# A change to a kernel

A Trainium2 kernel in raw Bass. Each change is traced through the code before it is run; then its result is given, and at the end why.

## The inputs

From the reference program:

~~~python
D_MODEL = 1024
BATCH = 1
SEQ = 1024
DEPTH = 1
CHUNK = 64
QUERY_BLOCK = 128
FOX_HEAD_DIM = 64
N_FOX_HEADS = (D_MODEL // 2) // FOX_HEAD_DIM
D_FOX = N_FOX_HEADS * FOX_HEAD_DIM
GDN_HEAD_DIM = 128
N_GDN_HEADS = (D_MODEL // 2) // GDN_HEAD_DIM
D_GDN = N_GDN_HEADS * GDN_HEAD_DIM
D_MIX = D_FOX + D_GDN
CONV_K = 4
D_FF = 4 * D_MODEL
EPS = 1e-6
PROJ_SIZES = (D_FOX, D_FOX, D_FOX, N_FOX_HEADS, D_GDN, D_GDN, D_GDN, N_GDN_HEADS, N_GDN_HEADS, D_GDN)
D_PROJ = sum(PROJ_SIZES)
kernel_name = "fox_gdn_hymba_sandwich_block"
_drawn_inputs = setup_inputs
def setup_inputs(seed: int = 0) -> dict:
    key = jax.random.key(seed)
    ks = jax.random.split(key, 16)
    f32 = jnp.float32
    def gain(k, n):
        return 1.0 + 0.1 * jax.random.normal(k, (n,), f32)
    x = jax.random.normal(ks[0], (BATCH, SEQ, D_MODEL), f32)
    pre_mix_norm = gain(ks[1], D_MODEL)
    w_in = jax.random.normal(ks[2], (D_MODEL, D_PROJ), f32) * D_MODEL ** -0.5
    fox_f_bias = 3.0 + 0.5 * jax.random.normal(ks[3], (N_FOX_HEADS,), f32)
    fox_out_norm = gain(ks[4], FOX_HEAD_DIM)
    gdn_conv_w = jax.random.normal(ks[5], (CONV_K, 3 * D_GDN), f32) * CONV_K ** -0.5
    gdn_a_log = jnp.log(jax.random.uniform(ks[6], (N_GDN_HEADS,), f32, 1.0, 16.0))
    dt = jnp.exp(jax.random.uniform(ks[7], (N_GDN_HEADS,), f32, np.log(1e-3), np.log(1e-1)))
    gdn_dt_bias = dt + jnp.log(-jnp.expm1(-dt))
    gdn_out_norm = gain(ks[8], GDN_HEAD_DIM)
    w_out = jax.random.normal(ks[9], (D_MIX, D_MODEL), f32) * D_MIX ** -0.5
    post_mix_norm = gain(ks[10], D_MODEL)
    pre_mlp_norm = gain(ks[11], D_MODEL)
    w_up = jax.random.normal(ks[12], (D_MODEL, D_FF), f32) * D_MODEL ** -0.5
    w_down = jax.random.normal(ks[13], (D_FF, D_MODEL), f32) * D_FF ** -0.5
    post_mlp_norm = gain(ks[14], D_MODEL)
    return {"x": x, "pre_mix_norm": pre_mix_norm, "w_in": w_in, "fox_f_bias": fox_f_bias,
            "fox_out_norm": fox_out_norm, "gdn_conv_w": gdn_conv_w, "gdn_a_log": gdn_a_log,
            "gdn_dt_bias": gdn_dt_bias, "gdn_out_norm": gdn_out_norm, "w_out": w_out,
            "post_mix_norm": post_mix_norm, "pre_mlp_norm": pre_mlp_norm, "w_up": w_up,
            "w_down": w_down, "post_mlp_norm": post_mlp_norm}
def setup_inputs(seed=0):
    import zlib
    import numpy as np
    out = dict(_drawn_inputs(seed))
    spreads = {}
    factors = {}
    for name, (base, spread) in spreads.items():
        noise = np.random.default_rng([zlib.crc32(name.encode()), seed]).standard_normal(out[name].shape)
        drawn = base * np.exp(spread * noise) if base else spread * noise
        out[name] = __import__('jax').numpy.asarray(drawn.astype(out[name].dtype))
    for name, factor in factors.items():
        out[name] = (out[name] * factor).astype(out[name].dtype)
    return out
~~~

## The kernel

This version passes the check below. Parts that the changes do not touch are left out, as marked.

~~~python
from contextlib import ExitStack
import concourse.bass as bass
from concourse import mybir
F32 = mybir.dt.float32
F32R = mybir.dt.float32r
BF16 = mybir.dt.bfloat16
ALU = mybir.AluOpType
ACT = mybir.ActivationFunctionType
AX_X = mybir.AxisListType.X
P = 128
SEQ = 1024
D = 1024
KT = D // P
NT = SEQ // P
HALF = SEQ // 2
D_FF = 4 * D
FT = D_FF // P
CHUNK = 64
NCHUNK = SEQ // CHUNK
FOX_HEADS, FOX_DIM = 8, 64
GDN_HEADS, GDN_DIM = 4, 128
D_GDN = GDN_HEADS * GDN_DIM
D_FOX = FOX_HEADS * FOX_DIM
TAPS = 4
EPS = 1e-6
# ... lines 26 to 28 left out
GQ = FF + FOX_HEADS
# ... lines 30 to 32 left out
GZ = GA + GDN_HEADS
BLOCKS = (FV, GZ, GQ, GK, GV, FQ, FK)
NB = len(BLOCKS)
# ... lines 36 to 51 stand in the diff
    ("TX", 1, 2), ("XR", 1, 2), ("TX", 0, 4), ("XR", 0, 4), ("X", 1, 3), ("X", 0, 5),
    ("TX", 1, 3), ("XR", 1, 3), ("XR", 0, 5), ("X", 1, 4), ("W", 0, 0), ("U", 0, 0),
    ("TX", 1, 4), ("XR", 1, 4), ("X", 1, 5), ("XR", 1, 5), ("W", 1, 0), ("U", 1, 0),
# ... lines 55 to 60 left out
def with_projection(fills):
    steps = len(PREP_UNITS) * KT
    out, step, due = [], 0, []
# ... lines 64 to 96 left out
FILLS = [s for s in PREP_FILLS if s[0] not in ("gl", "decay")]
FILL = numbered(FILLS)
ACT_READS = ("fv", "z", "knT", "qnT", "qdT", "kbT", "X", "W")
DVE_READS = ("k", "q", "v", "N", "A", "M0", "TX", "XR", "U")
_act, _dve, _pool = [], [], []
for _s in PREP_FILLS:
    _w, _g, _l = _s
    if _w in ("k", "q"):
        _act.append(("square", _w, _g))
        _dve += [("mean", _w, _g), _s]
        _pool.append(("power", _w, _g))
# ... lines 108 to 121 stand in the diff
        _pool += [("level", _g, 0), ("R0", _g)]
    if _w == "M0":
        _pool.append(("level", _g, 1))
    if _w == "X" and _l < LEVELS - 1:
        _pool.append(("level", _g, _l + 1))
ACT_PREP, DVE_PREP, POOL_PREP = numbered(_act), numbered(_dve), numbered(_pool)
NFILL, NA, ND, NP_ = len(FILLS), len(_act), len(_dve), len(_pool)
FOX_TILES = [(hh, qb) for hh in range(2) for qb in range(NT)]
FOX_CHUNKS = [(i, c) for i, (_, qb) in enumerate(FOX_TILES) for c in range(qb // 4 + 1)]
FOX_CHUNK = {c: n for n, c in enumerate(FOX_CHUNKS)}
# ... lines 132 to 137 stand in the diff
def slot_of(b):
    return b % 2
def block_before_in_slot(g, b):
# ... lines 141 to 146 left out
def wide(ap, n):
    return ap.unsqueeze(2).to_broadcast([ap.shape[0], ap.shape[1], n])
def stacked(ap, n):
    return ap.unsqueeze(1).to_broadcast([ap.shape[0], n, ap.shape[1]])
def build(nc, x, pre_mix_norm, w_in, fox_f_bias, fox_out_norm, gdn_conv_w, gdn_a_log,
# ... lines 152 to 158 left out
    with ExitStack() as ctx:
        def sem(name):
            return ctx.enter_context(nc.semaphore(name))
        def held(scope, name, shape, dt=F32):
            return scope.enter_context(nc.sbuf_tensor(name, shape, dt))
# ... lines 164 to 172 left out
        big_hi = big.enter_context(nc.sbuf_tensor("big_hi", [P, KT, SEQ], F32R, side="right"))
# ... lines 174 to 176 left out
        mix = ExitStack()
# ... lines 178 to 182 left out
        c_raw = held(mix, "c_raw", [P, 4, SEQ])
# ... lines 184 to 186 left out
        minus_half = held(mix, "minus_half", [P, 16])
        gates_all = held(mix, "gates_all", [P, 4, GDN_HEADS, NT])
        conv_all = held(mix, "conv_all", [P, TAPS * 3 * GDN_HEADS])
        fox_norm_row = held(mix, "fox_norm_row", [P, FOX_DIM])
        gdn_norm_row = held(mix, "gdn_norm_row", [P, GDN_DIM])
# ... lines 192 to 210 left out
        gemm_read = sem("gemm_read")
# ... lines 212 to 216 left out
        gates_ready = sem("gates_ready")
        taps_ready = sem("taps_ready")
        conv_step = sem("conv_step")
        silu_done = sem("silu_done")
        head_gates = sem("head_gates")
        head_taps = sem("head_taps")
        g_row_loaded = sem("g_row_loaded")
        cum_row_loaded = sem("cum_row_loaded")
        filled = sem("filled")
        act_prep = sem("act_prep")
        dve_prep = sem("dve_prep")
        pool_prep = sem("pool_prep")
# ... lines 229 to 235 left out
        o_read = sem("o_read")
# ... lines 237 to 239 left out
        q_ready = sem("q_ready")
        fox_scored = sem("fox_scored")
        fox_max = sem("fox_max")
# ... lines 243 to 247 left out
        fox_pv = sem("fox_pv")
        fox_inv = sem("fox_inv")
        fox_read = sem("fox_read")
# ... lines 251 to 256 stand in the diff
        x_n = [held(first, f"x_n{s}", [P, D]) for s in range(2)]
        x_sq = held(first, "x_sq", [P, D])
        x_ss = held(first, "x_ss", [P, NT])
# ... lines 260 to 263 left out
        keep = held(first, "keep", [P, SEQ])
# ... lines 265 to 273 left out
        cum_row = held(mix, "cum_row", [P, SEQ])
        decay = held(mix, "decay", [P, NT, P])
        v_tok = held(mix, "v_tok", [P, NT, P])
        z_tok = held(mix, "z_tok", [P, NT, P])
        kn = held(mix, "kn", [P, 4, P])
        qn = held(mix, "qn", [P, 4, P])
        kd = held(mix, "kd", [P, NT, P])
        kbg = held(mix, "kbg", [P, 2, 4, P])
        vb = held(mix, "vb", [P, 2, 4, P])
        knT = held(mix, "knT", [P, 4, P])
        qnT = held(mix, "qnT", [P, 4, P])
        kbT = held(mix, "kbT", [P, 4, P])
        qdT = held(mix, "qdT", [P, NT, P])
# ... lines 287 to 290 left out
        xb = held(mix, "xb", [P, 2, 4, P])
# ... lines 292 to 296 left out
        probs = [m.rearrange("p g t d -> p (g t d)") for m in (n_low[:, :, :, :], n_lev[:, :, :, :])]
        probs_t = [held(mix, f"probs_t{s}", [P, 4, P]) for s in range(2)]
        fox_out = held(mix, "fox_out", [P, NT, 2, FOX_DIM])
        g_head = held(mix, "g_head", [P, 4, NT])
        g_last = held(mix, "g_last", [P, NCHUNK])
        sums = held(mix, "sums", [P, 2, 4])
        means = held(mix, "means", [P, 2, 4])
        powers = held(mix, "powers", [P, 2, 4])
        row_max = held(mix, "row_max", [P, 2])
# ... lines 306 to 311 stand in the diff
        u_all = xb[:, :, :, :].rearrange("p g t d -> p (g t) d")
        w_all = t_inv[:, :, :, :].rearrange("p g t d -> p (g t) d")
        PARAM_LOADS = 10
        GATE_ROWS_DONE = 7
        def turned_gates(row):
# ... lines 317 to 322 stand in the diff
            return bank(f).rearrange("p (t d) -> p t d", t=4)
        def first_stage_over(eng):
            eng.wait_ge(x_lo, NT)
            eng.wait_ge(gates_ready, 5)
# ... lines 327 to 329 left out
        h2_hi = held(late, "h2_hi", [P, KT, SEQ], F32R)
# ... lines 331 to 392 left out
        def _(sp):
# ... lines 394 to 412 left out
            def load_block(jn, b, first_col):
# ... lines 414 to 418 left out
                sp.dma_start(w_raw[s][:, :, :], w_in_k[:, :, bass.ds(first_col + BLOCKS[b], P)]).then_inc(w_loaded[s], 16)
# ... lines 420 to 426 left out
            sp.wait_ge(gate_dve, GATE_ROWS_DONE)
            sp.dma_start(gate_dram[0:FOX_HEADS, :], gate_rows[ROW_CUM:ROW_CUM + FOX_HEADS, :]).then_inc(stored, 16)
# ... lines 429 to 444 stand in the diff
                    sp.dma_start(w_raw[slot_of(c)][:, :, :], w_out_k[:, :, c * P:(c + 1) * P]).then_inc(w_loaded[slot_of(c)], 16)
# ... lines 446 to 461 stand in the diff
                head(j, True)
            head(GDN_HEADS - 1, False)
            head_loop_over(sp)
            for t in range(NT):
# ... lines 466 to 469 left out
                if t == 0:
                    sp.dma_start(post_mix_row[:, :], post_mix_norm.rearrange("(a d) -> a d", a=1).to_broadcast([P, D])).then_inc(late_loaded, 16)
# ... lines 472 to 478 left out
            def load_down(h, f, s):
                row = sp.snap(f * P)
# ... lines 481 to 507 left out
        def _(act):
# ... lines 509 to 557 left out
            for n in range(2):
                act.wait_ge(gemm_done, n + 1)
                nc.scalar.activation(gate_y[:, n * HALF:(n + 1) * HALF], gemm_ps[:, n * HALF:(n + 1) * HALF], ACT.Identity,
                                     bias=row_bias[:, :]).then_inc(gemm_read, 1)
# ... lines 562 to 587 left out
            def head(j, with_gemm):
                for step in PREP:
                    what, g, lev = step
                    if what in ("out", "split"):
                        ahead, u = PREP_UNITS[g] if g < len(PREP_UNITS) else (1, SCAN_UNITS[0])
                        if what == "out" and (with_gemm or not ahead):
                            unit(u, j + ahead)
                        elif what == "split" and (with_gemm or not ahead):
                            split_hi(j + ahead, u // 2)
                        elif what == "out":
# ... lines 598 to 612 stand in the diff
                        dst = {"fv": v_tok[:, 4 * g:4 * g + 4, :], "z": z_tok[:, 4 * g:4 * g + 4, :],
# ... lines 614 to 619 stand in the diff
                def p_chunk(i, c):
                    n = FOX_CHUNK[(i, c)]
                    if n % 2 == 1:
                        return
                    nb = min(4, FOX_TILES[i][1] + 1 - 4 * c)
# ... lines 625 to 629 left out
                def queries_hi(i):
                    hh, qb = FOX_TILES[i]
                    if i >= 2:
# ... lines 633 to 642 stand in the diff
                        nk = (FOX_TILES[i][1] + 1) * P
                        act.wait_ge(fox_neg_max, j * NFT + i + 1)
                        nc.scalar.activation(probs[i % 2][:, 0:nk], probs[i % 2][:, 0:nk], ACT.Exp, bias=neg_max[:, i % 2:i % 2 + 1],
                                             accum_out=row_sum[:, i:i + 1]).then_inc(fox_exp, 1)
                        rows, (g, tt) = slice(64 * (i % 2), 64 * (i % 2) + 64), divmod(i // 2, 4)
                        act.wait_ge(scan_o, j * NCHUNK + i + 1)
                        nc.scalar.activation(xb[rows, g, tt, :], scan_b[rows, 0:P], ACT.Copy).then_inc(o_read, 1)
                    if i >= 1 and FOX_TILES[i - 1][1] >= 4:
                        p_chunk(i - 1, 1)
                    if with_gemm and i in SCAN_SPLITS:
                        split_hi(j + 1, SCAN_SPLITS[i])
                    if with_gemm and i in SCAN_OUTS:
# ... lines 655 to 664 stand in the diff
                g = gemm_block(GDN_HEADS, c)
                act.wait_ge(w_loaded[slot_of(c)], loads_before(GDN_HEADS, c) * 16)
                act.wait_ge(gemm_done, 2 * gemm_block(GDN_HEADS, 0))
# ... lines 668 to 737 left out
        def _(dve):
# ... lines 739 to 747 left out
            def unit(u, jn, first_tap=0, last_tap=TAPS - 1):
                b, n = u // 2, u % 2
                if b == NB - 1:
                    cols = slice(n * HALF, (n + 1) * HALF)
                    for hh in range(2):
                        hr, other = head_rows(hh), head_rows(1 - hh)
                        dve.wait_ge(k_hi_ready, (jn * 4 + 2 * n) + hh + 1)
                        step = nc.vector.tensor_tensor(k_split[hh][other, cols], gemm_ps[hr, cols], k_split[hh][hr, cols].bitcast(F32), ALU.subtract)
# ... lines 756 to 759 left out
                kind = CONV_BLOCKS.index(b)
                done = (jn * 6 + 2 * kind + n) * TAPS
# ... lines 762 to 771 left out
            def x_lo_part(t):
                dve.wait_ge(x_hi, t + 1)
                cols = slice(t * P, (t + 1) * P)
                nc.vector.tensor_tensor(big_lo[:, :, cols], banks(2 + 2 * (t % 2), 2).rearrange("p (k m) -> p k m", k=KT),
                                        big_hi[:, :, cols].bitcast(F32), ALU.subtract).then_inc(x_lo, 1)
            for t in range(NT):
# ... lines 778 to 786 left out
                nc.vector.scalar_tensor_tensor(out=x_n[t % 2][:, :], in0=x_in[t % 4][:, :], scalar=x_rs[:, t:t + 1], in1=pre_row[:, :],
                                               op0=ALU.mult, op1=ALU.mult).then_inc(x_normed, 1)
            x_lo_part(NT - 1)
            dve.wait_ge(w_hi_ready, 1)
            nc.vector.tensor_tensor(w_lo[0][:, :, :], w_raw[0][:, :, :], w_hi[0][:, :, :].bitcast(F32), ALU.subtract).then_inc(w_lo_ready, 1)
            split_lo(0, 0)
# ... lines 793 to 798 stand in the diff
            r_rows = slice(ROW_REST, ROW_REST + GDN_HEADS)
            dve.wait_ge(gate_act, 5)
            dve.wait_ge(gate_pool, 1)
            nc.vector.scalar_tensor_tensor(out=gate_in[fox_rows, :], in0=gate_y[fox_rows, :], scalar=0.0, in1=gate_u[fox_rows, :],
                                           op0=ALU.min, op1=ALU.subtract, reverse1=True).then_inc(gate_dve, 1)
            nc.vector.scalar_tensor_tensor(out=gate_in[g_rows, :], in0=gate_y[g_rows, :], scalar=0.0, in1=gate_u[g_rows, :],
                                           op0=ALU.max, op1=ALU.add).then_inc(gate_dve, 1)
            dve.wait_ge(gate_dve, 2)
            nc.vector.tensor_scalar(gate_in[g_rows, :], gate_in[g_rows, :], row_a[g_rows, 1:2], -1.0, ALU.mult, ALU.mult).then_inc(gate_dve, 1)
            dve.wait_ge(gate_dve, 3)
            nc.vector.tensor_tensor_scan(gate_rows[:, :], keep[:, :], gate_in[:, :], 0.0, ALU.mult, ALU.add).then_inc(gate_dve, 1)
# ... lines 810 to 813 left out
            nc.vector.tensor_tensor(gate_rows[r_rows, :].rearrange("p (n c) -> p n c", c=CHUNK),
                                    by_chunk[:, :, CHUNK - 1:CHUNK].to_broadcast([GDN_HEADS, NCHUNK, CHUNK]), by_chunk,
                                    ALU.subtract).then_inc(gate_dve, 1)
            dve.wait_ge(gate_turned, 1)
            nc.vector.tensor_copy(conv_all[:, :], fox_t[:, 0:TAPS * 3 * GDN_HEADS]).then_inc(gates_ready, 1)
            dve.wait_ge(gates_ready, 1)
            head_taps_copy(0)
            def split_and_unit(u, jn):
                if u % 2 == 0:
                    split_lo(jn, u // 2 + 1)
                unit(u, jn)
# ... lines 825 to 832 stand in the diff
            def head(j, with_gemm):
                base = j * ND + 1
                nc.vector.tensor_copy(g_head[:, :, :], gates_all[:, :, bass.ds(j, 1), :].rearrange("p k h t -> p k (h t)")).then_inc(head_gates, 1)
                if with_gemm:
                    dve.wait_ge(conv_step, j * 6 * TAPS + 6 * TAPS)
                    head_taps_copy(j + 1)
                dve.wait_ge(head_gates, j + 1)
                for step in PREP:
# ... lines 841 to 853 left out
                    four = slice(4 * g, 4 * g + 4)
# ... lines 855 to 874 left out
                    elif what == "TX":
                        nc.vector.tensor_tensor(t_inv[:, g, :, :], t_inv[:, g, :, :], src, ALU.subtract).then_inc(dve_prep, 1)
                    elif what == "XR":
                        nc.vector.tensor_tensor(r_inv[:, g, :, :], r_inv[:, g, :, :], src, ALU.subtract).then_inc(dve_prep, 1)
                    elif what == "U":
                        nc.vector.tensor_copy(xb[:, g, :, :], src).then_inc(dve_prep, 1)
                def p_chunk(i, c):
# ... lines 882 to 884 left out
                    nb = min(4, FOX_TILES[i][1] + 1 - 4 * c)
                    dve.wait_ge(fox_turned, j * NFC + n + 1)
# ... lines 887 to 892 stand in the diff
                        rows, (g, tt) = slice(64 * (i % 2), 64 * (i % 2) + 64), divmod(i // 2, 4)
                        dve.wait_ge(scan_v, j * NCHUNK + i + 1)
                        nc.vector.tensor_tensor(v_new[rows, :], xb[rows, g, tt, :], scan_a[rows, 0:P], ALU.subtract).then_inc(v_new_ready, 1)
                        nk = (FOX_TILES[i][1] + 1) * P
                        dve.wait_ge(fox_scored, j * NFT + i + 1)
                        if i == 0 or i == NT:
                            dve.wait_ge(cum_row_loaded, j * 32 + 16 * (i // NT + 1))
                        if i >= 2:
                            dve.wait_ge(fox_pv, j * NFC + FOX_CHUNK[(i - 2, FOX_TILES[i - 2][1] // 4)] + 1)
                        nc.vector.memset(wait_holder[:, :], 0.0)
                        nc.vector.tensor_tensor_reduce(out=probs[i % 2][:, 0:nk], in0=fox_s[:, 0:nk], in1=cum_row[:, 0:nk], scale=1.0,
                                                       scalar=LOWEST, op0=ALU.add, op1=ALU.max,
                                                       accum_out=row_max[:, i % 2:i % 2 + 1]).then_inc(fox_max, 1)
# ... lines 906 to 908 left out
                        nc.vector.scalar_tensor_tensor(out=state[:, :], in0=state[:, :], scalar=g_last[:, i:i + 1], in1=scan_a[:, P:2 * P],
                                                       op0=ALU.mult, op1=ALU.add).then_inc(state_ready, 1)
                    if i >= 1:
                        hh, qb = FOX_TILES[i - 1]
                        p_chunk(i - 1, 0)
                        if qb >= 4:
                            p_chunk(i - 1, 1)
                        dve.wait_ge(fox_exp, j * NFT + i)
                        nc.vector.reciprocal(row_inv[:, i - 1:i], row_sum[:, i - 1:i]).then_inc(fox_inv, 1)
                        if i == 1:
                            dve.wait_ge(stored, j * 32 + 32)
# ... lines 920 to 947 stand in the diff
                dve.wait_ge(w_lo_ready, g)
                cols = slice(c * P, (c + 1) * P)
                nc.vector.tensor_tensor(big_lo[:, :, cols], w_raw[slot_of(c)][:, :, :], big_hi[:, :, cols].bitcast(F32), ALU.subtract).then_inc(w_lo_ready, 1)
# ... lines 951 to 954 left out
            def m_lo_part(t):
                dve.wait_ge(m_hi_ready, t + 1)
                nc.vector.tensor_tensor(m_lo[t % 2][:, :, :], fox_s.rearrange("p (k m) -> p k m", k=KT), m_hi[t % 2][:, :, :].bitcast(F32),
                                        ALU.subtract).then_inc(m_lo_ready, 1)
            def h2_lo_part(t):
                dve.wait_ge(h2_hi_ready, t + 1)
                cols = slice(t * P, (t + 1) * P)
# ... lines 962 to 1033 left out
        def _(pool):
# ... lines 1035 to 1041 left out
            for t in range(NT):
                pool.wait_ge(x_mean, t + 1)
                nc.gpsimd.tensor_tensor(x_rs[:, t:t + 1], x_ms[:, t:t + 1], minus_half[:, 0:1], ALU.pow).then_inc(x_power, 1)
            first_stage_over(pool)
            def head(j, with_gemm):
                base = j * NP_
                pool.wait_ge(head_gates, j + 1)
                for step in PREP:
                    what, g, lev = step
                    four = slice(4 * g, 4 * g + 4)
                    if what in ("k", "q"):
                        side = 0 if what == "k" else 1
                        pool.wait_ge(dve_prep, j * ND + 1 + DVE_PREP[("mean", what, g)])
# ... lines 1055 to 1071 stand in the diff
                    elif what == "N":
                        pool.wait_ge(dve_prep, j * ND + 1 + DVE_PREP[step])
                        level(j, g, 0)
                        pool.wait_ge(pool_prep, base + POOL_PREP[("level", g, 0)])
                        nc.gpsimd.tensor_tensor(r_inv[:, g, :, :], stacked(ident, 4), n_lev[:, g, :, :], ALU.subtract).then_inc(pool_prep, 1)
                    elif what == "M0":
                        pool.wait_ge(filled, j * NFILL + FILL[step])
                        pool.wait_ge(pool_prep, base + POOL_PREP[("R0", g)])
# ... lines 1080 to 1083 left out
                for i, (hh, qb) in enumerate(FOX_TILES):
                    hr = head_rows(hh)
                    pool.wait_ge(q_hi_ready, (j * NFT + i) * 2 + 2)
                    if i >= 2:
                        pool.wait_ge(fox_scored, j * NFT + i - 1)
                    nc.gpsimd.tensor_tensor(q_lo[i % 2][hr, :], q_fox[hr, qb * P:(qb + 1) * P], q_hi[i % 2][hr, :].bitcast(F32),
                                            ALU.subtract).then_inc(q_ready, 1)
                    if i - 1 in (SCAN_SPLITS if with_gemm else W_OUT_STEPS):
                        pool.wait_ge(q_ready, j * NFT + i + 1)
                    if with_gemm and i - 1 in SCAN_SPLITS:
# ... lines 1094 to 1102 stand in the diff
                g = gemm_block(jn, b)
                pool.wait_ge(w_hi_ready, g + 1)
                pool.wait_ge(w_lo_ready, g)
                nc.gpsimd.tensor_tensor(w_lo[slot_of(b)][:, :, :], w_raw[slot_of(b)][:, :, :], w_hi[slot_of(b)][:, :, :].bitcast(F32),
                                        ALU.subtract).then_inc(w_lo_ready, 1)
                pool.wait_ge(w_lo_ready, g + 1)
            def w_out_lo(c):
                g = gemm_block(GDN_HEADS, c)
                cols = slice(c * P, (c + 1) * P)
# ... lines 1112 to 1127 left out
        def _(pe):
            def unit_part(s, n, k):
# ... lines 1130 to 1134 left out
                last = nc.tensor.matmul(acc, w_lo[s][:, k, :], rhs_hi, start=False, stop=(k == KT - 1))
# ... lines 1136 to 1155 left out
            for t in range(NT):
# ... lines 1157 to 1159 left out
                for k in range(KT):
                    last = nc.tensor.transpose(banks(2 + 2 * (t % 2), 2)[:, k * P:(k + 1) * P], x_n[t % 2][:, k * P:(k + 1) * P], ident)
# ... lines 1162 to 1171 left out
            for t in range(NT):
                last = nc.tensor.transpose(banks(2, 2)[:, t * P:(t + 1) * P], gate_rows[:, t * P:(t + 1) * P], ident)
# ... lines 1174 to 1177 left out
            def four_products(f, lhs, rhs):
                for i in range(4):
                    last = nc.tensor.matmul(bank(f)[:, i * P:(i + 1) * P], lhs(i), rhs(i), start=True, stop=True)
                last.then_inc(filled, 1)
            def four_turned(f, src):
                for i in range(4):
                    last = nc.tensor.transpose(bank(f)[:, i * P:(i + 1) * P], src(i), ident)
                last.then_inc(filled, 1)
            def head(j, with_gemm):
                pe.wait_ge(fox_read, j * NFT + 1)
                def after_act(name):
                    pe.wait_ge(act_prep, j * NA + ACT_PREP[name])
                def after_dve(name):
                    pe.wait_ge(dve_prep, j * ND + 1 + DVE_PREP[name])
                def after_pool(name):
                    pe.wait_ge(pool_prep, j * NP_ + POOL_PREP[name])
                for step in PREP:
                    what, g, lev = step
                    if what == "part":
                        unit_index, k = divmod(g, KT)
                        ahead, u = PREP_UNITS[unit_index]
                        if with_gemm or not ahead:
                            part(u, j + ahead, k)
                        continue
                    if what in ("gl", "decay", "out", "split"):
                        continue
                    if step == ("z", 0, 0):
                        pe.wait_ge(silu_done, j + 1)
                    f = FILL[step] - 1
                    if f >= NFILL_BANKS:
                        old = FILLS[f - NFILL_BANKS]
                        (after_act if old[0] in ACT_READS else after_dve)(old)
                    tok = [slice((4 * g + i) * P, (4 * g + i + 1) * P) for i in range(4)]
                    if what == "fv":
                        four_turned(f, lambda i: v_fox[:, tok[i]])
                    elif what in ("z", "k", "q", "v"):
                        kind = {"z": CZ, "k": CK, "q": CQ, "v": CV}[what]
                        four_turned(f, lambda i: c_raw[:, kind, tok[i]])
                    elif what == "knT":
                        after_dve(("k", g, 0))
                        four_turned(f, lambda i: kn[:, i, :])
                    elif what == "qnT":
                        after_dve(("q", g, 0))
                        four_turned(f, lambda i: qn[:, i, :])
                    elif what == "qdT":
                        after_pool(("qd", g))
# ... lines 1224 to 1230 stand in the diff
                    elif what == "A":
                        four_products(f, lambda i: knT[:, i, :], lambda i: qnT[:, i, :])
                    elif what == "M0":
                        after_pool(("level", g, 0))
                        four_turned(f, lambda i: n_lev[:, g, i, :])
                    elif what == "X":
                        after_pool(("level", g, lev))
                        after_dve(("TX", g, lev - 1) if lev > 1 else ("M0", g, 0))
                        four_products(f, lambda i: n_lev[:, g, i, :], lambda i: t_inv[:, g, i, :])
                    elif what == "TX":
                        after_act(("X", g, lev))
                        if lev > 1:
                            after_dve(("XR", g, lev - 1))
                        four_products(f, lambda i: r_inv[:, g, i, :], lambda i: xb[:, g, i, :])
                    elif what == "XR":
                        after_act(("X", g, lev))
                        if lev > 1:
                            after_dve(("XR", g, lev - 1))
# ... lines 1249 to 1254 stand in the diff
                after_act(("W", 1, 0))
                after_dve(("U", 1, 0))
                def turn(i, c):
# ... lines 1258 to 1260 left out
                    for kb in range(4 * c, min(4 * c + 4, FOX_TILES[i][1] + 1)):
                        last = nc.tensor.transpose(fox_t[:, (kb - 4 * c) * P:(kb - 4 * c + 1) * P], probs[i % 2][:, kb * P:(kb + 1) * P], ident)
                    last.then_inc(fox_turned, 1)
                def times_v(i, c):
# ... lines 1265 to 1268 left out
                    for kb in range(4 * c, min(4 * c + 4, qb + 1)):
                        last = nc.tensor.matmul(fox_o[:, 0:FOX_DIM], probs_t[n % 2][:, kb - 4 * c, :], v_tok[:, kb, hh * FOX_DIM:(hh + 1) * FOX_DIM],
# ... lines 1271 to 1276 left out
                for i in range(NCHUNK + 1):
                    if i < NCHUNK:
# ... lines 1279 to 1286 left out
                        hh, qb = FOX_TILES[i]
# ... lines 1288 to 1321 left out
            def turn_mixed(t):
# ... lines 1323 to 1325 left out
                for k in range(KT):
                    last = nc.tensor.transpose(fox_s[:, k * P:(k + 1) * P], w_raw[t % 2][:, k, :], ident)
# ... lines 1328 to 1410 left out
    row, col = np.arange(P)[:, None], np.arange(P)[None, :]
# ... lines 1412 to 1422 left out
def kernel(**inputs):
# ... lines 1424 to 1431 left out
    for name, a in given.items():
        arrays[f"in_{name}_dram"] = a
        args.append(nc.dram_tensor(f"in_{name}_dram", a.shape, _mybir.dt.from_np(a.dtype), kind="ExternalInput").ap())
    for i, (shape, dtype) in enumerate(_OUTS):
        dt = _mybir.dt.from_np(_np.dtype(dtype))
        args.append(nc.dram_tensor(f"out_{i}_dram", shape, dt, kind="ExternalOutput").ap())
    args.append(nc.dram_tensor("mixed", (SEQ, P + D), F32, kind="Internal").ap())
    args.append(nc.dram_tensor("gate_dram", (FOX_HEADS + GDN_HEADS, SEQ), F32, kind="Internal").ap())
# ... lines 1440 to 1443 left out
~~~

## The check

Each version is built for the chip and then run in the instruction-level simulator with its race detector on. The run must end, and the outputs must be finite and agree with the reference within bounds. A version can fail by a data race, a semaphore race, a deadlock, NaN or inf, wrong values, a read of memory that it has not written, or a refusal by the build. The simulator fills memory that was never written with NaN and refuses most reads of bytes that still belong to an earlier tile.

## Change 1, to the kernel above

~~~diff
--- before.py
+++ after.py
@@ -36,16 +36,16 @@
 CONV_BLOCKS = (2, 3, 4)
 CQ, CK, CV, CZ = range(4)
 ROW_CUM, ROW_BETA, ROW_G, ROW_REST = 0, 32, 64, 96
-BETA, G_SUM, G_EXP, G_REST = range(4)
+BETA, MINUS_G, G_EXP, G_REST = range(4)
 IDENT, DECAY_MASK, LEVEL_MASK = 0, 1, 2
 N_CONST = 2 + LEVELS
 PREP_FILLS = [
-    ("gl", 0, 0), ("fv", 0, 0), ("fv", 1, 0), ("z", 0, 0), ("z", 1, 0),
-    ("k", 0, 0), ("q", 0, 0), ("v", 0, 0), ("v", 1, 0), ("decay", 0, 0),
-    ("knT", 0, 0), ("qnT", 0, 0),
-    ("qdT", 0, 0), ("kbT", 0, 0), ("N", 0, 0), ("A", 0, 0), ("k", 1, 0), ("q", 1, 0),
-    ("M0", 0, 0), ("knT", 1, 0), ("qnT", 1, 0), ("X", 0, 1),
-    ("TX", 0, 1), ("XR", 0, 1), ("qdT", 1, 0), ("kbT", 1, 0), ("N", 1, 0), ("A", 1, 0),
+    ("fv", 0, 0), ("fv", 1, 0),
+    ("k", 0, 0), ("q", 0, 0), ("z", 0, 0), ("z", 1, 0), ("v", 0, 0), ("v", 1, 0),
+    ("gl", 0, 0), ("decay", 0, 0),
+    ("knT", 0, 0), ("kbT", 0, 0), ("N", 0, 0), ("qnT", 0, 0), ("A", 0, 0), ("qdT", 0, 0),
+    ("M0", 0, 0), ("k", 1, 0), ("q", 1, 0), ("X", 0, 1), ("knT", 1, 0), ("kbT", 1, 0),
+    ("TX", 0, 1), ("XR", 0, 1), ("N", 1, 0), ("qnT", 1, 0), ("A", 1, 0), ("qdT", 1, 0),
     ("X", 0, 2),
     ("M0", 1, 0), ("TX", 0, 2), ("XR", 0, 2), ("X", 1, 1), ("X", 0, 3),
     ("TX", 1, 1), ("XR", 1, 1), ("TX", 0, 3), ("XR", 0, 3), ("X", 1, 2), ("X", 0, 4),
@@ -108,14 +108,16 @@
     elif _w == "gl":
         _act.append(_s)
     elif _w == "decay":
-        _pool += [("decay", 1), ("decay", 2)]
+        _pool.append(("decay", 0))
         _act.append(_s)
     elif _w in ACT_READS:
         _act.append(_s)
     elif _w in DVE_READS:
         _dve.append(_s)
     if _w == "knT":
-        _pool += [("kd", _g), ("kb", _g), ("kbg", _g)]
+        _pool += [("kb", _g), ("kd", _g)]
+    if _w == "kbT":
+        _pool.append(("kbg", _g))
     if _w == "qnT":
         _pool.append(("qd", _g))
     if _w == "N":
@@ -132,6 +134,8 @@
 NFT, NFC = len(FOX_TILES), len(FOX_CHUNKS)
 SCAN_OUTS = {(KT * n + KT - 1) // SCAN_STEP_PARTS: u for n, u in enumerate(SCAN_UNITS)}
 SCAN_SPLITS = {1: 3, 6: 4, 11: 5}
+Z_STEP = 4
+MEANS_STEP = 11
 W_OUT_STEPS = {2: 4, 4: 5, 9: 6, 11: 7}
 def gemm_block(jn, b):
     return 1 + NB * jn + b
@@ -251,6 +255,7 @@
         tail_square = sem("tail_square")
         tail_dve = sem("tail_dve")
         tail_power = sem("tail_power")
+        z_normed = sem("z_normed")
         mixed_ready = sem("mixed_ready")
         first = ExitStack()
         x_in = [held(first, f"x_in{s}", [P, D]) for s in range(4)]
@@ -306,6 +311,8 @@
         neg_max = held(mix, "neg_max", [P, 2])
         row_sum = held(mix, "row_sum", [P, NFT])
         row_inv = held(mix, "row_inv", [P, NFT])
+        sq_scratch = held(mix, "sq_scratch", [P, FOX_DIM])
+        sq_scratch2 = held(mix, "sq_scratch2", [P, GDN_DIM])
         tail_ss = held(mix, "tail_ss", [P, 16 + NT])
         tail_ms = held(mix, "tail_ms", [P, 16 + NT])
         tail_rs = tail_ms
@@ -317,6 +324,12 @@
             return banks(2, 2).rearrange("p (t r) -> p t r", r=P)[:, :, row:row + GDN_HEADS].rearrange("p t h -> p h t")
         def head_rows(hh):
             return slice(hh * FOX_DIM, (hh + 1) * FOX_DIM)
+        TAIL_HALF = NT + NT // 2
+        def tail_fox(hh):
+            return hh * TAIL_HALF
+        def tail_gdn(g):
+            return g * TAIL_HALF + NT
+        TAIL_SQUARES = (NT + NT // 2, NFT + NT)
         def bank(f):
             return fill_banks[f % NFILL_BANKS]
         def bank4(f):
@@ -429,16 +442,18 @@
             sp.dma_start(gate_dram[FOX_HEADS:FOX_HEADS + GDN_HEADS, :], gate_rows[ROW_G:ROW_G + GDN_HEADS, :]).then_inc(stored, 16)
             sp.wait_ge(stored, 32)
             first_stage_over(sp)
+            def load_g_row(row):
+                sp.dma_start(decay[:, :, :].rearrange("p t d -> p (t d)"),
+                             gate_dram[bass.ds(row, 1), :].to_broadcast([P, SEQ])).then_inc(g_row_loaded, 16)
+            def load_cum_row(row):
+                sp.dma_start(cum_row[:, :], gate_dram[bass.ds(row, 1), :].to_broadcast([P, SEQ])).then_inc(cum_row_loaded, 16)
+            load_g_row(FOX_HEADS)
+            load_cum_row(0)
             def head(j, with_gemm):
                 looped = not isinstance(j, int)
-                g_row = sp.snap(j + FOX_HEADS) if looped else j + FOX_HEADS
-                cum_rows = [sp.snap(j * 2 + hh) if looped else j * 2 + hh for hh in range(2)]
+                next_g_row = sp.snap(j + (FOX_HEADS + 1)) if looped else 0
+                cum_rows = [sp.snap(j * 2 + hh) if looped else j * 2 + hh for hh in (1, 2)]
                 mixed_cols = [j * P + P + c for c in (0, D_FOX)]
-                sp.wait_ge(dve_prep, j * ND + 1)
-                sp.dma_start(decay[:, :, :].rearrange("p t d -> p (t d)"),
-                             gate_dram[bass.ds(g_row, 1), :].to_broadcast([P, SEQ])).then_inc(g_row_loaded, 16)
-                sp.wait_ge(fox_max, j * NFT + 1)
-                sp.dma_start(cum_row[:, :], gate_dram[bass.ds(cum_rows[0], 1), :].to_broadcast([P, SEQ])).then_inc(cum_row_loaded, 16)
                 def load_w_out(c):
                     g = gemm_block(j + 1, c)
                     sp.wait_ge(w_lo_ready, block_before_in_slot(g, c) + 1)
@@ -446,16 +461,21 @@
                 for b in range(NB - 1 if with_gemm else KT - 2):
                     load_block(j + 1, b, j * P + P) if with_gemm else load_w_out(b)
                 sp.wait_ge(fox_max, j * NFT + 1 + NT)
-                sp.dma_start(cum_row[:, :], gate_dram[bass.ds(cum_rows[1], 1), :].to_broadcast([P, SEQ])).then_inc(cum_row_loaded, 16)
+                load_cum_row(cum_rows[0])
                 if with_gemm:
                     load_block(j + 1, NB - 1, j * P + P)
                 else:
                     for c in range(KT - 2, KT):
                         load_w_out(c)
-                sp.wait_ge(mixed_ready, j * 2 + 1)
+                if with_gemm:
+                    sp.wait_ge(dve_prep, (j + 1) * ND + 1)
+                    load_g_row(next_g_row)
+                    sp.wait_ge(fox_max, j * NFT + (NFT + 1))
+                    load_cum_row(cum_rows[1])
+                sp.wait_ge(mixed_ready, j * 2 + 2)
                 sp.dma_start(mixed[:, bass.ds(mixed_cols[0], P)].rearrange("(t p) c -> p t c", p=P),
                              fox_out[:, :, :, :].rearrange("p t h d -> p t (h d)")).then_inc(stored, 16)
-                sp.wait_ge(mixed_ready, j * 2 + 2)
+                sp.wait_ge(mixed_ready, j * 2 + 3)
                 sp.dma_start(mixed[:, bass.ds(mixed_cols[1], P)].rearrange("(t p) c -> p t c", p=P),
                              u_all).then_inc(stored, 16)
             with sp.Fori(0, GDN_HEADS - 1) as j:
@@ -598,15 +618,19 @@
                             w_out_hi(u)
                     elif what == "gl":
                         act.wait_ge(g_row_loaded, j * 16 + 16)
+                        act.wait_ge(fox_read, j * NFT + 1)
                         last = decay[:, :, :].rearrange("p t d -> p (t d)")[:, CHUNK - 1::CHUNK]
                         nc.scalar.activation(g_last[:, :], last, ACT.Exp).then_inc(act_prep, 1)
                     elif what == "decay":
-                        act.wait_ge(pool_prep, j * NP_ + POOL_PREP[("decay", 2)])
-                        nc.scalar.activation(decay[:, :, :], decay[:, :, :], ACT.Exp).then_inc(act_prep, 1)
+                        act.wait_ge(head_gates, j + 1)
+                        act.wait_ge(pool_prep, j * NP_ + POOL_PREP[("decay", 0)])
+                        for t in range(NT):
+                            last = nc.scalar.activation(decay[:, t, :], decay[:, t, :], ACT.Exp, bias=g_head[:, MINUS_G, t:t + 1])
+                        last.then_inc(act_prep, 1)
                     elif what in ("k", "q"):
                         act.wait_ge(filled, j * NFILL + FILL[step])
                         if what == "k" and g == 1:
-                            act.wait_ge(pool_prep, j * NP_ + POOL_PREP[("kbg", 0)])
+                            act.wait_ge(pool_prep, j * NP_ + POOL_PREP[("kd", 0)])
                         dst = kn if what == "k" else qn
                         nc.scalar.activation(dst[:, :, :], bank4(FILL[step] - 1), ACT.Square).then_inc(act_prep, 1)
                     elif what in ACT_READS:
@@ -614,6 +638,8 @@
                                "knT": knT[:, :, :], "qnT": qnT[:, :, :], "kbT": kbT[:, :, :],
                                "qdT": qdT[:, 4 * g:4 * g + 4, :], "X": xb[:, g, :, :], "W": t_inv[:, g, :, :]}[what]
                         act.wait_ge(filled, j * NFILL + FILL[step])
+                        if what == "z":
+                            act.wait_ge(mixed_ready, j * 2 + 1)
                         if what == "X" and lev == 1:
                             act.wait_ge(stored, j * 32 + 32)
                         nc.scalar.activation(dst, bank4(FILL[step] - 1), ACT.Copy).then_inc(act_prep, 1)
@@ -633,10 +659,24 @@
                         act.wait_ge(fox_scored, j * NFT + i - 1)
                     for rows in (head_rows(hh), head_rows(1 - hh)):
                         nc.scalar.activation(q_hi[i % 2][rows, :], q_fox[head_rows(hh), qb * P:(qb + 1) * P], ACT.Copy).then_inc(q_hi_ready, 1)
+                def fox_square(i):
+                    hh, qb = FOX_TILES[i]
+                    act.wait_ge(fox_read, j * NFT + i + 2)
+                    nc.scalar.activation(sq_scratch[:, 0:FOX_DIM], fox_out[:, qb, hh, :], ACT.Square,
+                                         accum_out=tail_ss[:, tail_fox(hh) + qb:tail_fox(hh) + qb + 1]).then_inc(tail_square, 1)
+                def gdn_square(t):
+                    g, tt = divmod(t, 4)
+                    act.wait_ge(o_read, j * NCHUNK + 2 * t + 2)
+                    nc.scalar.activation(sq_scratch2[:, :], xb[:, g, tt, :], ACT.Square,
+                                         accum_out=tail_ss[:, tail_gdn(g) + tt:tail_gdn(g) + tt + 1]).then_inc(tail_square, 1)
                 queries_hi(0)
                 for i in range(NCHUNK + 1):
                     if i + 1 < NCHUNK:
                         queries_hi(i + 1)
+                    if i >= 2:
+                        fox_square(i - 2)
+                        if i % 2 == 0:
+                            gdn_square(i // 2 - 1)
                     if i >= 1:
                         p_chunk(i - 1, 0)
                     if i < NCHUNK:
@@ -655,10 +695,7 @@
                         unit(SCAN_OUTS[i], j + 1)
                     if not with_gemm and i in W_OUT_STEPS:
                         w_out_hi(W_OUT_STEPS[i])
-                act.wait_ge(fox_read, j * NFT + NFT + 1)
-                nc.scalar.activation(probs[0][:, :], fox_out[:, :, :, :].rearrange("p t h d -> p (t h d)"), ACT.Square).then_inc(tail_square, 1)
-                act.wait_ge(o_read, j * NCHUNK + NCHUNK)
-                nc.scalar.activation(probs[1][:, :], u_all.rearrange("p t d -> p (t d)"), ACT.Square).then_inc(tail_square, 1)
+                fox_square(NFT - 1)
                 if with_gemm:
                     silu_all(j + 1)
             def w_out_hi(c):
@@ -793,6 +830,7 @@
             nc.vector.tensor_copy(ident_bf[:, :], ident).then_inc(dve_prep, 1)
             nc.vector.tensor_copy(causal_bf[:, :], causal[:, :]).then_inc(fox_max, 1)
             nc.vector.memset(taps_in[:, 0:TAPS - 1], 0.0).then_inc(fox_read, 1)
+            nc.vector.memset(wait_holder[:, :], 0.0).then_inc(mixed_ready, 1)
             fox_rows = slice(ROW_CUM, ROW_CUM + FOX_HEADS)
             g_rows = slice(ROW_G, ROW_G + GDN_HEADS)
             b_rows = slice(ROW_BETA, ROW_BETA + GDN_HEADS)
@@ -825,8 +863,8 @@
             for u in range(4):
                 split_and_unit(u, 0)
             dve.wait_ge(gate_turned, 2)
-            for kind, row in ((BETA, ROW_BETA), (G_SUM, ROW_G)):
-                nc.vector.tensor_copy(gates_all[:, kind, :, :], turned_gates(row)).then_inc(gates_ready, 1)
+            nc.vector.tensor_copy(gates_all[:, BETA, :, :], turned_gates(ROW_BETA)).then_inc(gates_ready, 1)
+            nc.vector.tensor_scalar(gates_all[:, MINUS_G, :, :], turned_gates(ROW_G), -1.0, None, ALU.mult).then_inc(gates_ready, 1)
             for u in range(4, 10):
                 split_and_unit(u, 0)
             first_stage_over(dve)
@@ -887,6 +925,23 @@
                     if n >= 2:
                         dve.wait_ge(fox_pv, j * NFC + n - 1)
                     nc.vector.tensor_copy(probs_t[1][:, 0:nb, :], fox_t[:, 0:nb * P].rearrange("p (t d) -> p t d", t=nb)).then_inc(pt_dve, 1)
+                def tail_means(h):
+                    f, g = slice(tail_fox(h), tail_fox(h) + NT), slice(tail_gdn(h), tail_gdn(h) + NT // 2)
+                    dve.wait_ge(tail_square, j * (NFT + NT) + TAIL_SQUARES[h])
+                    nc.vector.tensor_scalar(tail_ms[:, f], tail_ss[:, f], 1.0 / FOX_DIM, EPS, ALU.mult, ALU.add).then_inc(tail_dve, 1)
+                    nc.vector.tensor_scalar(tail_ms[:, g], tail_ss[:, g], 1.0 / GDN_DIM, EPS, ALU.mult, ALU.add).then_inc(tail_dve, 1)
+                def tail_norm(h):
+                    t0 = j * 10 + 6 * h
+                    fo, u, z = fox_out[:, :, h, :], xb[:, h, :, :], z_tok[:, 4 * h:4 * h + 4, :]
+                    dve.wait_ge(tail_power, j * 2 + h + 1)
+                    nc.vector.tensor_tensor(fo, fo, wide(tail_rs[:, tail_fox(h):tail_fox(h) + NT], FOX_DIM), ALU.mult).then_inc(tail_dve, 1)
+                    nc.vector.tensor_tensor(u, u, wide(tail_rs[:, tail_gdn(h):tail_gdn(h) + NT // 2], GDN_DIM), ALU.mult).then_inc(tail_dve, 1)
+                    dve.wait_ge(tail_dve, t0 + 3)
+                    done = mixed_ready if h == 1 else tail_dve
+                    nc.vector.tensor_tensor(fo, fo, stacked(fox_norm_row[:, :], NT), ALU.mult).then_inc(done, 1)
+                    dve.wait_ge(z_normed, j + 1)
+                    dve.wait_ge(tail_dve, t0 + 4)
+                    nc.vector.tensor_tensor(u, u, z, ALU.mult).then_inc(done, 1)
                 nc.vector.memset(state[:, :], 0.0).then_inc(state_ready, 1)
                 for i in range(NCHUNK + 1):
                     if i < NCHUNK:
@@ -920,28 +975,16 @@
                         dve.wait_ge(fox_inv, j * NFT + i)
                         dve.wait_ge(fox_pv, j * NFC + FOX_CHUNK[(i - 1, qb // 4)] + 1)
                         nc.vector.tensor_scalar(fox_out[:, qb, hh, :], fox_o[:, 0:FOX_DIM], row_inv[:, i - 1:i], None, ALU.mult).then_inc(fox_read, 1)
+                    if i == MEANS_STEP:
+                        tail_means(0)
+                    if i == MEANS_STEP + 1:
+                        tail_norm(0)
                     if with_gemm and i in SCAN_OUTS:
                         unit(SCAN_OUTS[i], j + 1, 0, 1)
                     if with_gemm and i - 1 in SCAN_OUTS:
                         unit(SCAN_OUTS[i - 1], j + 1, 2, 3)
-                t0 = j * 7
-                dve.wait_ge(tail_square, j * 2 + 1)
-                nc.vector.tensor_reduce(tail_ss[:, 0:16], probs[0][:, :].rearrange("p (a d) -> p a d", d=FOX_DIM), AX_X, ALU.add).then_inc(tail_dve, 1)
-                dve.wait_ge(tail_square, j * 2 + 2)
-                nc.vector.tensor_reduce(tail_ss[:, 16:16 + NT], probs[1][:, :].rearrange("p (a d) -> p a d", d=GDN_DIM), AX_X, ALU.add).then_inc(tail_dve, 1)
-                dve.wait_ge(tail_dve, t0 + 2)
-                nc.vector.tensor_scalar(tail_ms[:, 0:16], tail_ss[:, 0:16], 1.0 / FOX_DIM, EPS, ALU.mult, ALU.add).then_inc(tail_dve, 1)
-                nc.vector.tensor_scalar(tail_ms[:, 16:16 + NT], tail_ss[:, 16:16 + NT], 1.0 / GDN_DIM, EPS, ALU.mult, ALU.add).then_inc(tail_dve, 1)
-                dve.wait_ge(tail_power, j * 2 + 2)
-                fo = fox_out[:, :, :, :].rearrange("p t h d -> p (t h) d")
-                nc.vector.tensor_tensor(fo, fo, wide(tail_rs[:, 0:16], FOX_DIM), ALU.mult).then_inc(tail_dve, 1)
-                nc.vector.tensor_tensor(u_all, u_all, wide(tail_rs[:, 16:16 + NT], GDN_DIM), ALU.mult).then_inc(tail_dve, 1)
-                dve.wait_ge(tail_dve, t0 + 5)
-                nc.vector.tensor_tensor(fo, fo, stacked(fox_norm_row[:, :], 16), ALU.mult).then_inc(mixed_ready, 1)
-                dve.wait_ge(tail_dve, t0 + 6)
-                nc.vector.tensor_tensor(u_all, u_all, stacked(gdn_norm_row[:, :], NT), ALU.mult).then_inc(tail_dve, 1)
-                dve.wait_ge(tail_dve, t0 + 7)
-                nc.vector.tensor_tensor(u_all, u_all, z_tok[:, :, :], ALU.mult).then_inc(mixed_ready, 1)
+                tail_means(1)
+                tail_norm(1)
             def w_out_lo(c):
                 g = gemm_block(GDN_HEADS, c)
                 dve.wait_ge(w_hi_ready, g + 1)
@@ -1055,17 +1098,14 @@
                         nc.gpsimd.tensor_tensor(powers[:, side, :], means[:, side, :], minus_half[:, 0:4], ALU.pow).then_inc(pool_prep, 1)
                     elif what == "decay":
                         pool.wait_ge(act_prep, j * NA + ACT_PREP[("gl", 0, 0)])
-                        nc.gpsimd.tensor_tensor(decay[:, :, :], decay[:, :, :], wide(g_head[:, G_SUM, :], P), ALU.subtract).then_inc(pool_prep, 1)
-                        pool.wait_ge(pool_prep, base + POOL_PREP[("decay", 1)])
                         nc.gpsimd.tensor_tensor(decay[:, :, :], decay[:, :, :], stacked(const[:, DECAY_MASK, :], NT), ALU.add).then_inc(pool_prep, 1)
                     elif what == "knT":
                         pool.wait_ge(dve_prep, j * ND + 1 + DVE_PREP[("k", g, 0)])
+                        nc.gpsimd.tensor_tensor(kbg[:, g, :, :], kn[:, :, :], wide(g_head[:, BETA, four], P), ALU.mult).then_inc(pool_prep, 1)
                         nc.gpsimd.tensor_tensor(kd[:, four, :], kn[:, :, :], wide(g_head[:, G_REST, four], P), ALU.mult).then_inc(pool_prep, 1)
+                    elif what == "kbT":
                         pool.wait_ge(filled, j * NFILL + FILL[step])
-                        pool.wait_ge(pool_prep, base + POOL_PREP[("kd", g)])
-                        nc.gpsimd.tensor_tensor(kn[:, :, :], kn[:, :, :], wide(g_head[:, BETA, four], P), ALU.mult).then_inc(pool_prep, 1)
-                        pool.wait_ge(pool_prep, base + POOL_PREP[("kb", g)])
-                        nc.gpsimd.tensor_tensor(kbg[:, g, :, :], kn[:, :, :], wide(g_head[:, G_EXP, four], P), ALU.mult).then_inc(pool_prep, 1)
+                        nc.gpsimd.tensor_tensor(kbg[:, g, :, :], kbg[:, g, :, :], wide(g_head[:, G_EXP, four], P), ALU.mult).then_inc(pool_prep, 1)
                     elif what == "qnT":
                         pool.wait_ge(filled, j * NFILL + FILL[step])
                         nc.gpsimd.tensor_tensor(qn[:, :, :], qn[:, :, :], wide(g_head[:, G_EXP, four], P), ALU.mult).then_inc(pool_prep, 1)
@@ -1094,9 +1134,19 @@
                         split_lo(j + 1, SCAN_SPLITS[i - 1])
                     if not with_gemm and i - 1 in W_OUT_STEPS:
                         w_out_lo(W_OUT_STEPS[i - 1])
-                pool.wait_ge(tail_dve, j * 7 + 4)
-                nc.gpsimd.tensor_tensor(tail_rs[:, 0:16], tail_ms[:, 0:16], minus_half[:, :], ALU.pow).then_inc(tail_power, 1)
-                nc.gpsimd.tensor_tensor(tail_rs[:, 16:16 + NT], tail_ms[:, 16:16 + NT], minus_half[:, 0:NT], ALU.pow).then_inc(tail_power, 1)
+                    if i == Z_STEP:
+                        pool.wait_ge(q_ready, j * NFT + i + 1)
+                        nc.gpsimd.tensor_tensor(z_tok[:, :, :], z_tok[:, :, :], stacked(gdn_norm_row[:, :], NT), ALU.mult).then_inc(z_normed, 1)
+                        pool.wait_ge(z_normed, j + 1)
+                    if i == MEANS_STEP + 1:
+                        pool.wait_ge(q_ready, j * NFT + i + 1)
+                        tail_powers(j, 0)
+                        pool.wait_ge(tail_power, j * 2 + 1)
+                tail_powers(j, 1)
+            def tail_powers(j, h):
+                cols = slice(h * TAIL_HALF, (h + 1) * TAIL_HALF)
+                pool.wait_ge(tail_dve, j * 10 + (6 * h + 2))
+                nc.gpsimd.tensor_tensor(tail_rs[:, cols], tail_ms[:, cols], minus_half[:, 0:TAIL_HALF], ALU.pow).then_inc(tail_power, 1)
             def level(j, g, lev):
                 nc.gpsimd.tensor_tensor(n_lev[:, g, :, :], n_low[:, g, :, :], stacked(const[:, LEVEL_MASK + lev, :], 4), ALU.mult).then_inc(pool_prep, 1)
             def split_lo(jn, b):
@@ -1224,7 +1274,7 @@
                         four_turned(f, lambda i: qn[:, i, :])
                     elif what == "kbT":
                         after_pool(("kb", g))
-                        four_turned(f, lambda i: kn[:, i, :])
+                        four_turned(f, lambda i: kbg[:, g, i, :])
                     elif what == "N":
                         after_act(("kbT", g, 0))
                         four_products(f, lambda i: knT[:, i, :], lambda i: kbT[:, i, :])
@@ -1249,6 +1299,7 @@
                         four_products(f, lambda i: xb[:, g, i, :], lambda i: r_inv[:, g, i, :])
                     elif what == "W":
                         after_dve(("XR", g, LEVELS - 1))
+                        after_pool(("kbg", g))
                         four_products(f, lambda i: kbg[:, g, i, :], lambda i: r_inv[:, g, i, :])
                     elif what == "U":
                         four_products(f, lambda i: r_inv[:, g, i, :], lambda i: vb[:, g, i, :])
~~~

### Trace

1. The diff in order.
 - Constants: `G_SUM` becomes `MINUS_G`. `PREP_FILLS` is reordered: k and q of group 0 now precede both z fills, and gl moves behind v.
 - Pool numbering: one decay entry, `kb` before `kd`, `kbg` under kbT.
 - New `Z_STEP`, `MEANS_STEP`, semaphore `z_normed`, scratch `sq_scratch`/`sq_scratch2`, and the helpers `tail_fox`, `tail_gdn`, `TAIL_SQUARES`.
 - SP: g row and cum row are loaded one head ahead; `mixed_ready` waits move up by one.
 - ACT: gl waits `fox_read`; decay is eight biased Exps; z waits `mixed_ready`; squares move into the scan with `accum_out`.
 - DVE: an extra `mixed_ready` increment; negated gate; the tail is split into two halves.
 - Pool: one decay op, `kbg` built in place, z scaled by the norm at step 4, powers per half.
 - PE: kbT reads `kbg`; W waits `("kbg", g)`.

2. Row loads. Is `cum_row_loaded` still counted right? Preload 16; DVE in head j waits `j * 32 + 16` at i=0 and `j * 32 + 32` at i=8. Head 0: 16, then 32. The end of head 0 adds a third load: 48 = 1*32+16. The rows are 2j+1 and 2j+2, and for j=2 the latter is 6, the first row of head 3. The g row is `j + 9`, which is head j+1. The overwrite guards are `dve_prep >= (j+1)*ND+1` and `fox_max >= j*NFT+17`, equal to the old guards written for head j+1. For head 0 the old waits were for 1 of each, raised early on DVE; the preload now follows `first_stage_over(sp)`, which waits `gates_ready` 5, a count that takes in later DVE work. Closed as far as the lines are printed.

3. Mixed stores. `mixed_ready` begins at 1 from the memset, plus 2 per head: fo gives 2j+2, u gives 2j+3. SP waits on exactly those. ACT's z waits 2j+1, meaning all of head j-1 is done. Both increments of a head come from DVE in order. Could SP stall before the stores? Its `fox_max` wait of 16j+17 is met by tile 15 of the same head. Closed.

4. Tail squares. ACT step i runs `fox_square(i-2)`, and `gdn_square(i//2-1)` when i is even. i=2: fox 0, gdn 0 (count 2). i=8: fox 6, gdn 3 (11). i=9: fox 7 (12 = `TAIL_SQUARES[0]`). i=16: fox 14, gdn 7 (23), then fox 15 (24 = NFT+NT). `fox_square(0)` waits `fox_read` 16j+2: the initial 1 plus tile 0, which DVE raises in its step 1, and no printed wait in DVE step 1 needs ACT step 2. `gdn_square(0)` waits `o_read` 2, from ACT's own steps 0 and 1. Columns: fox 0..7, gdn 8..11, fox 12..19, gdn 20..23 inside width 24. Closed.

5. Tail counts. `tail_dve` per head: means 2, norm(0) 4, means 2, norm(1) 2, total 10. Norm(0) waits t0+3 = 3 (first fo) and 4 (first u). For h=1, t0=6: waits 9 and 10, both right. Pool waits 2 and 8. At Pool i=12 the powers need DVE step 11, and DVE step 12 needs the power. Pool i=12 needs `q_hi_ready` from ACT step 11 and `split_lo` of block 5, whose `split_hi` is ACT step 11. No printed line closes a cycle. `xb[:, 0]` is last touched by the scan at i=7, so scaling it at step 12 is safe. `minus_half[:, 0:12]` fits in 16 columns.

6. z scaling on Pool at i=4. Who wrote `z_tok`? ACT in prep; Pool's wait `q_hi_ready` is on a later ACT instruction, and the Trainium skill describes ACT as strict FIFO. DVE reads after `z_normed`. Next overwrite: ACT after `mixed_ready`. Closed.

7. Decay and kbg. Decay is now exp((row + mask) + (-g)), the same expression. Pool waits for gl, ACT waits for pool's entry and for `head_gates`; the bias is a [P,1] SBUF operand. `kbg` is written as kn*beta, turned by PE after `("kb", g)`, multiplied by G_EXP only after `filled` of kbT, and W waits `("kbg", g)`. k of group 1 waits `("kd", 0)`, which follows `kb` both in the list and in issue. Closed.

8. Reordered fills on PE. The c_raw fills are z, k, q and v: `four_turned(f, lambda i: c_raw[:, kind, tok[i]])`. Which wait orders PE behind the producer of c_raw? In `head` the printed waits are `fox_read` at j*NFT+1, the bank-reuse wait, and `if step == ("z", 0, 0): pe.wait_ge(silu_done, j + 1)`. In the old list z came at f=2, before k, q and v, so one wait covered all four. In the new list the fills are fv(0) f=0, fv(1) f=1, k f=2, q f=3, z f=4. The wait line is unchanged, so k and q of group 0 are turned before it.

9. Does another wait cover k? The bank wait applies only if f >= NFILL_BANKS. Were NFILL_BANKS 2, k would wait `after_act(("fv", 0, 0))`, an ACT op issued after `silu_all(j)`. Its value is left out; but then the old z at f=2 would already have had that wait and its own `silu_done` wait would have been superfluous. A larger ring gives k no bank wait. `fox_read` 16j+1 is raised by DVE at the end of the previous scan. ACT waits for that same value in `fox_square(NFT - 1)` and only then calls `silu_all(j + 1)`, so that count is reached before silu starts. Interleaved "part" steps wait on lines left out; the few before f=2 would concern accumulators evacuated in the previous scan.

10. Is k really touched by silu? The body of `silu_all` is left out. ACT takes `Square` of the turned k straight from the bank, so k's silu must precede the turn, and `silu_done` is the only printed PE wait for c_raw, raised once per head. Hence PE reads `c_raw[:, CK, ...]` while ACT may still be rewriting it in place. In head 0 PE has the same gap: `fox_read` 1 comes from an early memset.

11. Weighing. Counts, columns, row indices and the kbg chain agree. The fault is the c_raw read for k and q of group 0, ahead of the `silu_done` wait: an SBUF write on ACT and an SBUF read on PE that nothing printed orders. Wrong values could follow too, but the detector would meet the unordered pair first. The remaining doubt is the hidden NFILL_BANKS and the hidden part waits. The forecast is a data race.

Verdict before the run: it fails with a data race (chance of passing: 10 in 100).

### Result

The version failed with a data race.

~~~text
RaceCondition: Single-core race (core 0)
WRITE(c_raw) without proper synchronization with prior op READ(c_raw) which is PE instruction #394, but this WRITE is only synchronized with PE instructions through #361.
Prior Instruction I-4398 :  PE Matmult out=[dt.float32@ps_set+2048:[[4096, 128], [1, 128]]] in=[dt.float32@const_set:[[1024, 128], [1, 128]], dt.float32@c_raw_set+1024:[[4096, 128], [1, 128]]] start_tensor_calc=True stop_tensor_calc=True is_transpose=True tile_size=(128, 128) tile_position=(0, 0) 
Current Instruction I-507 : ACT Activation wait:S[gemm_read]>=6 out=[dt.float32@c_raw_set:[[4096, 128], [1, 4096]]] in=[dt.float32@c_raw_set:[[4096, 128], [1, 4096]], 0, 1, 0] func=ActivationFunctionType.Silu  update:S[silu_done]++1
~~~

## Trying a fix

Steps 8 to 10 found it: PE #394 reads `c_raw_set+1024`, kind CK, before silu's WRITE I-507; PE is ordered only through #361. The `silu_done` wait must precede k. The same slip: A now follows qnT, but N's kbT wait no longer covers it; A needs its own wait.

~~~diff
--- before.py
+++ after.py
@@ -1252,5 +1252,5 @@
                     if what in ("gl", "decay", "out", "split"):
                         continue
-                    if step == ("z", 0, 0):
+                    if step == ("k", 0, 0):
                         pe.wait_ge(silu_done, j + 1)
                     f = FILL[step] - 1
@@ -1280,4 +1280,5 @@
                         four_products(f, lambda i: knT[:, i, :], lambda i: kbT[:, i, :])
                     elif what == "A":
+                        after_act(("qnT", g, 0))
                         four_products(f, lambda i: knT[:, i, :], lambda i: qnT[:, i, :])
                     elif what == "M0":
~~~

k of group 0 is the first `c_raw` fill, so one wait there orders all later ones behind `silu_all`, which ACT issues before the head's fills. The wait in A orders the product behind ACT's copy of qnT, whose own fill PE has already issued, so neither wait closes a cycle. No increment is added and no count moves. What remains is a reordered dependence in left-out DVE or ACT lines; a pass is the more likely outcome. Chance of passing: 80 in 100.

The patched version failed with a data race.

~~~text
RaceCondition: Single-core race (core 0)
WRITE(sq_scratch) without proper synchronization with prior op WRITE(sq_scratch) which is Activation instruction #129, but this WRITE is only synchronized with Activation instructions through #126.
Prior Instruction I-855 : ACT Activation wait:S[fox_read]>=R[Activation_tmp_845] out=[dt.float32@sq_scratch_set:[[64, 128], [1, 64]], dt.float32@tail_ss_set+2:[[24, 128], [1, 1]]] in=[dt.float32@fox_out_set+256:[[1024, 128], [1, 64]], 0, 1, 0] func=ActivationFunctionType.Square  update:S[tail_square]++1
Current Instruction I-868 : ACT Activation wait:S[fox_read]>=R[Activation_tmp_858] out=[dt.float32@sq_scratch_set:[[64, 128], [1, 64]], dt.float32@tail_ss_set+3:[[24, 128], [1, 1]]] in=[dt.float32@fox_out_set+384:[[1024, 128], [1, 64]], 0, 1, 0] func=ActivationFunctionType.Square  update:S[tail_square]++1
~~~

### A second try, on top of the first

The c_raw race is gone; another that it hid shows. I-868, the square of tile 3, rewrites `sq_scratch` after I-855, tile 2's, Activation #129, with ACT synchronized only through #126. At i=5 its `fox_read` wait follows DVE's tile 3, which needs the exp of ACT's step 3, not the square of step 4. The line set off is `nc.scalar.activation(sq_scratch[:, 0:FOX_DIM], ...)`. Each square must wait for the squares before it. Before tile i, i fox and (i+1)//2 gdn squares have been issued: 0 at i=0, 5 at i=3, 23 at i=15, of 24 a head. `tail_square` counts exactly these. `sq_scratch2` needs nothing: `gdn_square(t)` waits for `o_read` of ACT's step 2t+1, issued after `gdn_square(t-1)` in step 2t.

~~~diff
--- before.py
+++ after.py
@@ -662,4 +662,5 @@
                 def fox_square(i):
                     hh, qb = FOX_TILES[i]
+                    act.wait_ge(tail_square, j * (NFT + NT) + (i + (i + 1) // 2))
                     act.wait_ge(fox_read, j * NFT + i + 2)
                     nc.scalar.activation(sq_scratch[:, 0:FOX_DIM], fox_out[:, qb, hh, :], ACT.Square,
~~~

Every fox square now waits for the completion of all squares issued before it, the last one of the previous head included, so each rewrite of `sq_scratch` is ordered. The counted increments come from earlier ACT instructions, so the wait closes no cycle, and no count changes. The remaining risk is a third fault behind this one: the heads' hand-over of `fox_out` and `xb`, or the early tail half, where left-out lines take part. Chance of passing: 80 in 100.

The patched version passed the check.

The pass bears out the `silu_done` and `sq_scratch` waits together; it was not run on a chip, and no run tests the `qnT` wait alone. The c_raw order is cured. The second try's "Each square must wait for the squares before it" asks too much: a rewrite of `sq_scratch` needs only the previous fox square. The count takes in the gdn squares as well because both kinds raise `tail_square`. For head 0 the call of `silu_all` stands in left-out lines, so the first try's statement that ACT issues it before the fills is inferred there.

## Why change 1 failed

In the passing kernel z was the first `c_raw` fill, so its wait protected k and q too. The deciding rule comes from the code and the Trainium skill's architecture overview: engines run in parallel, and unsynchronized access to one memory is a real hazard.

A chip could be harmed too, since PE may turn k before or during its Silu. Not run on a chip.

The second fault has its own rule: the check wants two writes of the same bytes of an SBUF buffer ordered by a wait or an explicit drain even when one engine issues both. Before the change the squares went to `probs[0]` and `probs[1]`, each written once per head there. No printed line reads `sq_scratch`, so its wait likely only satisfies the checker. The wait for `("qnT", g, 0)` orders a real read of `qnT`, and that pair was never shown failing.

The trace in hindsight. Step 8 decided it: z moved from f=2 to f=4 and took the wait with it, while k moved from f=4 to f=2, ahead of the wait. The first message settles the doubt in steps 9 and 10, which rested on the unprinted `NFILL_BANKS`, part waits and `silu_all` body.

Step 4 ends "Closed" after checking counts and columns, yet it never asked what orders one `fox_square` behind the last on `sq_scratch`. The second run failed there. `gdn_square` has such an order through its `o_read` wait; in the patched version the `tail_square` wait of the fox square issued just before it covers the previous gdn square too. Step 5 leaves out that `gdn_square(3)` reads `xb[:, 0]` at i=8; `TAIL_SQUARES[0]` = 12 covers that read, so the scaling at step 12 is safe as it says.

No step saw that A lost its cover: N's wait on kbT used to follow qnT, now precedes it. The trace named no second fault.

To carry over. When a fill list is reordered, find each wait tied to one named step or implied by an earlier step's wait (here `silu_done` at z, and kbT covering qnT), and check that it still precedes every read it used to cover. For each new scratch buffer, find the wait that orders one write behind the last, even on one engine.
